# A change to a kernel

A Trainium2 kernel in raw Bass. Each change is traced through the code before it is run; then its result is given, and at the end why.

## The inputs

From the reference program:

~~~python
D_MODEL = 2048
BATCH = 1
SEQ = 256
DEPTH = 1
MIX_WIDTH = D_MODEL // 2
N_BRANCHES = 3
EPS = 1e-6
CHUNK = 128
GM_WIDTH = MIX_WIDTH
GM_GROUP_CH = 128
GM_GROUPS = GM_WIDTH // GM_GROUP_CH
S5_WIDTH = MIX_WIDTH
S5_GROUP_CH = 16
S5_GROUPS = S5_WIDTH // S5_GROUP_CH
S5_STATE = 64
DT_MIN = 1e-3
DT_MAX = 1e-1
SB_WIDTH = MIX_WIDTH
SB_HEAD_DIM = 128
SB_HEADS = SB_WIDTH // SB_HEAD_DIM
SB_BLOCK = 128
PROJ_COLS = 2 * GM_WIDTH + S5_WIDTH + 3 * SB_WIDTH + N_BRANCHES * D_MODEL
D_FF = 4 * D_MODEL
CHUNK_2 = 64
D_A = 768
K_A = 31
POOL_WINDOWS = (2, 4, 8, 16)
N_POOL_GROUPS = 4
POOL_GROUP = 128
D_B = N_POOL_GROUPS * POOL_GROUP
D_C = 768
K_C = 3
D_IN = 2 * D_A + D_B + 3 * D_C
N_BRANCH = 3
D_FF_2 = 4 * D_MODEL
_first_inputs = second_inputs
_narrow_inputs = second_inputs
_drawn_inputs = setup_inputs
def setup_inputs(seed=0):
    out = dict(first_inputs(seed))
    for name, value in second_inputs(seed + 1).items():
        if name != "x":
            out[name + "_2"] = value
    return out
def setup_inputs(seed=0):
    import zlib
    import numpy as np
    out = dict(_drawn_inputs(seed))
    spreads = {}
    factors = {'gm_norm_g': 3.339,
     's5_lambda_re': 64.0,
     's5_lambda_im': 30.184,
     's5_log_dt': 30.168,
     's5_b_re': 42.136,
     's5_b_im': 42.216,
     's5_c_re': 41.984,
     's5_c_im': 41.72,
     's5_b_glu': 29.852}
    for name, (base, spread) in spreads.items():
        noise = np.random.default_rng([zlib.crc32(name.encode()), seed]).standard_normal(out[name].shape)
        drawn = base * np.exp(spread * noise) if base else spread * noise
        out[name] = __import__('jax').numpy.asarray(drawn.astype(out[name].dtype))
    for name, factor in factors.items():
        out[name] = (out[name] * factor).astype(out[name].dtype)
    return out
~~~

## The kernel

This version passes the check below. Parts that the changes do not touch are left out, as marked.

~~~python
from contextlib import ExitStack
import numpy as np
import concourse.bass as bass
from concourse import mybir
F32 = mybir.dt.float32
F32R = mybir.dt.float32r
ALU = mybir.AluOpType
ACT = mybir.ActivationFunctionType
P = 128
D = 2048
L = 256
EPS = 1e-6
NRAW = 4
NSPL = 4
AHEAD = 2
POOL_W = (2, 4, 8, 16)
PI_DOWN = 3.1415925
VECS = ("norm1_g", "norm2_g", "g_mix_2", "g_mlp_2", "gm_b_s", "ln_g_a_2", "ln_b_a_2", "b_dw_a_2", "pool_scale_2", "final_g",
        "s5_d")
NVEC = 118
V_N1, V_N2, V_MIX, V_MLP, V_GB, V_LG, V_LB, V_DB, V_PS, V_FIN, V_SD = 0, 16, 32, 48, 64, 72, 78, 84, 90, 94, 110
def consts():
# ... lines 23 to 35 left out
def build(nc, a, out):
    ctx = ExitStack()
    def sem(name):
        return ctx.enter_context(nc.semaphore(name))
    def sb(name, shape, dt=F32, to=ctx):
        n = int(np.prod(shape[1:]))
        whole = -(-n // 32) * 32
        t = to.enter_context(nc.sbuf_tensor(name, [P, whole], dt))
        names = "abc"[:len(shape) - 1]
        return t[:, 0:n].rearrange(f"p ({' '.join(names)}) -> p {' '.join(names)}", **dict(zip(names, shape[1:])))
    def row(ap, n):
        return ap.rearrange("(a n) -> a n", a=1).to_broadcast([P, n])
# ... lines 48 to 51 left out
    def block(name, w, nk, c0, n=512):
        B[name] = len(plan)
        plan.append((w, nk, c0, n))
    def mlp_blocks(tag, wi, wo):
        for j in range(9):
            if j < 8:
                for b in range(2):
                    block(("h" + tag, j, b), wi, 16, 1024 * j + 512 * b)
            if j > 0:
                for c in range(4):
                    block(("o" + tag, j - 1, c), wo[1024 * (j - 1):1024 * j, :], 8, 512 * c)
# ... lines 63 to 103 left out
    NU = len(units)
    def first(*name):
        return U0[B[name]]
    def last(*name):
        return UE[B[name]]
    GATES = [(g, c) for g, cs in (("ga", range(4)), ("gb", range(3)), ("gc", range(4)), ("gb", (3,)), ("g2b", range(4)),
                                  ("g2c", range(4)), ("g2a", range(4))) for c in cs]
    GN = {g: n for n, g in enumerate(GATES)}
# ... lines 112 to 134 left out
    hid_turned, hid_hi, hid_lo = sem("hidden_turned"), sem("hidden_hi"), sem("hidden_lo")
    ld_hid = sem("ld_hidden")
    za_sig, ua_prod, pads = sem("glu2_sigmoid"), sem("glu2_product"), sem("pads")
    ca_tap, bn, bn_sqrt, ln_done, lg_sig, va_done = (sem("ca_" + n) for n in ("tap", "stats", "sqrt", "norm", "sigmoid", "silu"))
    zc_prod, cc_tap, vc_done = sem("cc_product"), sem("cc_tap"), sem("cc_out")
    pool_hi = sem("pool_hi")
    x5_done, y_out, y_out_a = sem("final_gain"), sem("final_out"), sem("final_out_scalar")
    X = sb("X", [P, 2, D])
    XTH, XTL = sb("XTH", [P, 16, L], F32R), sb("XTL", [P, 16, L], F32R)
    RAW = [sb(f"RAW{i}", [P, 2, 512]) for i in range(NRAW)]
    WH = [sb(f"WH{i}", [P, 2, 512], F32R) for i in range(NSPL)]
    WL = [sb(f"WL{i}", [P, 2, 512], F32R) for i in range(NSPL)]
    pre = ExitStack()
    BS = sb("BS", [P, 2, 1024], to=pre)
    ABT = sb("ABT", [P, 2, 8, P], to=pre)
    pre.close()
    YAH, YAL = sb("YAH", [P, 8, L], F32R), sb("YAL", [P, 8, L], F32R)
    CST = sb("CST", [P, 5 * P])
    VEC = sb("VEC", [P, NVEC])
    DWT = sb("DWT", [P, 6, 34])
    ST = sb("ST", [P, 160])
    GBP = sb("GBP", [P, 2, 512])
    GB = [GBP[:, i, :] for i in range(2)]
    PR = GBP[:, :, :].rearrange("p a n -> p (a n)")[:, 0:768].rearrange("p (k j) -> p k j", j=32)
    JK = sb("JK", [P, 512])
    IDENT, TRI, ONES = CST[:, 0:P], CST[:, P:2 * P], CST[:, 2 * P:3 * P]
    AFTER, BOUND = CST[:, 3 * P:4 * P], CST[:, 4 * P:5 * P]
    ACC = ctx.enter_context(nc.psum_tensor("ACC", [P, 4, 512], F32))
    TB = [ctx.enter_context(nc.psum_tensor(f"TB{i}", [P, 512], F32)) for i in range(4)]
    st_used = [0]
    def stat(n):
        st_used[0] += n
        return ST[:, st_used[0] - n:st_used[0]]
    def sum_stat(n):
        return stat(2 * n).rearrange("p (h c) -> p h c", h=2)
    SUMS = [sum_stat(2 if r == 1 else 4) for r in range(7)]
    TOT, RS = [stat(2) for _ in range(7)], [stat(2) for _ in range(7)]
    R_X0, R_V, R_1, R_2, R_3, R_4, R_5 = range(7)
    SQUARED = (8, 12, 20, 28, 36, 44, 52)
    WIDTH = (D, 1024, D, D, D, D, D)
    R23 = stat(2)
    gain_x2 = stat(16)
    BNS, MV, LRS = [stat(12) for _ in range(2)], [stat(2) for _ in range(2)], [stat(1) for _ in range(2)]
    def rooted_at(r):
        return 3 * r + 3
    one = ExitStack()
    UT = sb("UT", [P, 8, L], to=one)
    GR = sb("GR", [P, 4096], to=one)
    s5 = ExitStack()
    CT = sb("CT", [P, 2, 1024], to=s5)
    CA_ = sb("CAK", [P, 2, 1024], to=s5)
    SS = sb("SS", [P, 2, 32, P], to=s5)
    AP = sb("AP", [P, 3, 32, 8], to=s5)
    A1 = sb("A1", [P, 2, 32], to=s5)
    TMP = sb("TMP", [P, 2, 2, 512], to=s5)
    s5.close()
    QKV = sb("QKV", [P, 2, 3072], to=one)
    QT = sb("QT", [P, 8, L], to=one)
    KT = sb("KT", [P, 8, L], to=one)
    SG = sb("SG", [P, 2, D], to=one)
    BGL = sb("BGL", [P, 1024], to=one)
    one.close()
    VG = GR[:, 0:2048].rearrange("p (a n) -> p a n", a=2)
    WS = GR[:, 2048:3072].rearrange("p (g s) -> p g s", g=8)
    GMG = GR[:, 3072:4096]
    UG = [GR[:, 3072:4096].rearrange("p (a n) -> p a n", a=2), X[:, 1, 0:1024].rearrange("p (a n) -> p a n", a=2)]
    SGA = GR[:, :].rearrange("p (a n) -> p a n", a=2)
    pool = SS[:, :, :, :].rearrange("p a j t -> p (a j t)")
    XS = pool[:, 0:4096].rearrange("p (a n) -> p a n", a=2)
    XST = pool[:, 4096:8192].rearrange("p (k t) -> p k t", k=16)
    BT = X[:, 0, :].rearrange("p (a q s) -> p a q s", a=2, q=8)
    XIN = X[:, 1, :].rearrange("p (a n) -> p a n", a=2)
    UP = X[:, 1, :].rearrange("p (q n) -> p q n", q=8)
    K0 = JK[:, 0:256].rearrange("p (q c) -> p q c", q=8)
    HW = 384
    SCAN = 3 * 29
    ZSb, SPb = QKV[:, 0, 0:4 * HW], QKV[:, 1, 0:4 * HW]
    ABZ = [pool[:, 4096 + 1024 * i:5120 + 1024 * i] for i in range(4)]
    CTV, CAV = ([t[:, i, :].rearrange("p (j c) -> p j c", c=32) for i in range(2)] for t in (CT, CA_))
    m1 = ExitStack()
    YB, HB, XB, HT, YT = {}, {}, {}, {}, {}
    YB["1"] = sb("YBH1", [P, 8, L], F32R, m1), sb("YBL1", [P, 8, L], F32R, m1)
    HB["1"] = [sb(f"HB{i}1", [P, 2, 512], F32, m1) for i in range(2)]
    HT["1"], YT["1"] = sb("HT1", [P, 2, 4, P], F32, m1), sb("YT1", [P, 8, P], F32, m1)
    XB["1"] = sb("XBH1", [P, 16, L], F32R, m1), sb("XBL1", [P, 16, L], F32R, m1)
    m1.close()
    two = ExitStack()
    MG = sb("MG", [P, 2, D], to=two)
    ZA = MG[:, :, :].rearrange("p a n -> p (a n)")[:, 0:3072].rearrange("p (a n) -> p a n", a=2)
    ZB = MG[:, :, :].rearrange("p a n -> p (a n)")[:, 3072:4096].rearrange("p (a n) -> p a n", a=2)
    ZCb = sb("ZCb", [P, 2 * 2304], to=two)
    ZC = ZCb[:, :].rearrange("p (a n) -> p a n", a=2)
    SG2 = ZCb[:, 0:2 * D].rearrange("p (a n) -> p a n", a=2)
    UA = sb("UA", [P, 6, 30 + L], to=two)
    CA = sb("CA", [P, 6, L], to=two)
    VT = sb("VT", [P, 2, 768], to=two)
    PC = sb("PC", [P, 6, 2 + L], to=two)
    GBT = sb("GBT", [P, 6, L], to=two)
    PM = sb("PM", [P, 4, 2, L], to=two)
    PT = sb("PT", [P, 4, L], to=two)
    WG = sb("WG", [P, 4, P], to=two)
    WGC = sb("WGC", [P, 6, L], to=two)
    two.close()
    BG = VT[:, :, :].rearrange("p a n -> p (a n)")
    FG = ZCb[:, 0:D]
    m2 = ExitStack()
    FG2 = sb("FG2", [P, D], F32, m2)
    YB["2"] = sb("YBH2", [P, 8, L], F32R, m2), sb("YBL2", [P, 8, L], F32R, m2)
    HB["2"] = [sb(f"HB{i}2", [P, 2, 512], F32, m2) for i in range(2)]
    HT["2"], YT["2"] = sb("HT2", [P, 2, 4, P], F32, m2), sb("YT2", [P, 8, P], F32, m2)
    XB["2"] = sb("XBH2", [P, 16, L], F32R, m2), sb("XBL2", [P, 16, L], F32R, m2)
    m2.close()
    TBU, used = {}, [0] * 4
    def banks(task, n, of):
        for i in range(n):
            b = of[i % len(of)]
            used[b] += 1
            TBU[task, i] = (b, used[b])
    banks("ab", 4, (0, 1, 2, 3))
    banks("ut", 4, (0, 1, 2, 3))
    for r in range(4):
        banks(("bu", r), 4, (0, 1, 2, 3))
    banks("k0", 1, (0,))
    banks("gm0", 4, (2, 3))
    banks("gm1", 4, (2, 3))
    for n in range(4):
        banks(("y", n), 1, (n,))
    banks("glu", 4, (0, 1, 2, 3))
    banks("at_t", 8, (0, 1, 2, 3))
    for hg in range(2):
        banks(("at_z", hg), 4, (0, 1, 2, 3))
        banks(("at_c", hg), 4, (0, 1, 2, 3))
        banks(("at_o", hg), 2, (0, 1))
    for task in ("m1", "x1"):
        banks(task, 8, (0, 1, 2, 3))
    banks("x2", 8, (0, 1, 2, 3))
    banks("ua", 3, (0, 1))
    for task, n in (("gbt", 3), ("pc", 3), ("pm", 2), ("wg", 2)):
        banks(task, n, (2, 3))
    banks("ca", 4, (0, 1))
    banks("lg", 3, (0, 1))
    for task in ("m2", "x3"):
        banks(task, 8, (0, 1, 2, 3))
    YA0 = {"gm0": 0, "gm1": 2, ("at_o", 0): 4, ("at_o", 1): 6}
    HN = {(tag, j, b): 16 * n + 2 * j + b for n, tag in enumerate("12") for j in range(8) for b in range(2)}
    TX0 = {"m1": 0, "x1": 8, "x2": 16, "m2": 24, "x3": 32}
    PUT0 = {"gt": 0, "yb": 4, "yc2": 8, "ya2": 11}
    before, behind = [[] for _ in range(NU + 1)], [[] for _ in range(NU + 1)]
    def at(task, unit, steps=1, pace=1.0):
        for i in range(steps):
            behind[unit + int(i / pace)].append(task)
    def at_front(task, unit):
        before[unit].append(task)
    at_front("x_split", 0)
    at("x_split", 0, 7)
    at("s5_par", 7, 3)
    at("x_norm", 10, 5)
    at("s5_mat", 14, 8)
    at("ab", 22, 2)
    at("s5_out", 23, 6)
    at("ut", 25)
    for r in range(4):
        at(("bu", r), 27 + r)
    at("s5_out", 29, 6)
    at("k0", 36)
    at("scan", 35, 71, 0.79)
    for n in range(4):
        at(("y", n), 35 + int(71 / 0.79) + n // 2)
    at(("ev", "s5in"), 14)
    at(("ev", "s5in"), 15)
    for name in ("v", "u", "glu"):
        for c in range(2):
            at(("ev", name), last(name, c))
    for c in range(6):
        at(("ev", "qkv"), max(last("qkv", c), 128))
    at("gm_tril", 32)
    at("v_norm", 32, 3)
    at("gm0", 41, 4)
    at("gm1", 49, 4)
    at("s5_gelu", 128)
    at("gt", 129, 4)
    at("glu_gate", 177, 4)
    at("at_t", 181, 8)
    for hg in range(2):
        at(("at_z", hg), 189 + 9 * hg)
        at(("at_s", hg), 190 + 9 * hg, 4)
        at(("at_c", hg), 195 + 9 * hg)
        at(("at_e", hg), 196 + 9 * hg)
        at(("at_o", hg), 197 + 9 * hg)
# ... lines 324 to 328 left out
    for br in ("ba", "bc", "bb", "b2b", "b2c", "b2a"):
        for c in range(4):
            at_front(("branch", br), last(br, c) + (1 if (br, c) in (("bb", 3), ("b2a", 3)) else 2))
    for tag, br, w in (("m1", "bb", "wo1"), ("m2", "b2a", "wo2")):
        for c in range(4):
            at(("turn", tag), last(br, c) + 3, 2)
# ... lines 335 to 371 left out
    x0 = a["x"][0].rearrange("(h p) n -> p h n", p=P)
    o = out[0].rearrange("(h p) n -> h p n", p=P)
    bg1, bg2 = a["b_gate"][0], a["b_gate_2"][0].rearrange("(n d) -> n d", n=3)
    GBIAS = {"ga": bg1[0], "gb": bg1[1], "gc": bg1[2], "g2a": bg2[0], "g2b": bg2[1], "g2c": bg2[2]}
    def evicted(e, *name):
        b = B[name]
        e.wait_ge(acc[b % 2], b // 2 + 1)
    def multiplied(e, *name):
        e.wait_ge(mm, last(*name) + 1)
    def filled(e, *use):
        b, n = TBU[use]
        e.wait_ge(full[b], n)
        return TB[b]
    def emptied(e, *use):
        b, n = TBU[use]
        e.wait_ge(free[b], n)
    def freed(ins, *use):
        ins.then_inc(free[TBU[use][0]], 1)
    def by_tokens(y):
        return y.rearrange("p k (t i) -> p t k i", t=8)
    def run(e, stream, tasks):
        live = {name: make() for name, make in tasks.items()}
        for u in range(NU + 1):
            stream(u, lambda: [next(live[t], None) for t in before[u] if t in live])
            for t in behind[u]:
                if t in live:
                    next(live[t], None)
    blk = ctx.enter_context(nc.Block())
    @blk.sync
    def _(e):
        e.dma_start(VEC[:, :], a["vecs"]).then_inc(ld["vec"], 16)
        early = [(XST[:, 2 * k:2 * k + 2, :], a["x_t"][2 * P * k:2 * P * (k + 1), :].rearrange("(k p) t -> p k t", p=P), ld_xt[k])
                 for k in range(8)]
        early.append((PR[:, 0:3, :], a["s5_p"], ld["s5p"]))
        early += [(XS[:, :, 256 * k:256 * k + 256], x0[:, :, 256 * k:256 * k + 256], ld_x0[k]) for k in range(8)]
        early.append((CST[:, :], a["cst"], ld["cst"]))
        early += [(BS[:, k, :], a["s5_bs"][:, k, :], ld["s5bt"]) for k in range(2)]
        early += [(CT[:, k, :], a["s5_ct"][:, k, :], ld["s5c"]) for k in range(2)]
        early += [(X[:, 0, 512 * k:512 * k + 512], a["s5_bt"][:, 512 * k:512 * k + 512], ld["s5b"]) for k in range(4)]
        early.append((GMG, row(a["gm_norm_g"][0], 1024), ld["gmg"]))
        early += [(WS[:, 4 * k:4 * k + 4, :], a["gm_wt"][:, 4 * k:4 * k + 4, :], ld["gw"]) for k in range(2)]
        early.append((DWT[:, :, :], a["taps"], ld["dw"]))
        for u in range(NU):
            if u < len(early):
                dst, src, landed = early[u]
                e.dma_start(dst, src).then_inc(landed, 16)
            for n, (g, c) in enumerate(GATES):
                if u == first(g, c) + 6:
                    if n >= 2:
                        evicted(e, *GATES[n - 2])
                    else:
                        e.wait_ge(c_done, 6)
                    e.dma_start(GB[n % 2], row(GBIAS[g][512 * c:512 * c + 512], 512)).then_inc(ld_gb[n % 2], 16)
            if u == 132:
                for k in range(4):
                    emptied(e, ("y", k), 0)
                e.dma_start(BGL[:, :], row(a["s5_b_glu"][0], 1024)).then_inc(ld["bgl"], 16)
            if u == first("wo1", 0) + 10:
                filled(e, "m1", 6)
                filled(e, "m1", 7)
                e.dma_start(X[:, :, :], x0).then_inc(ld["x"], 16)
            if u == first("za", 0) + 6:
                multiplied(e, "o1", 7, 3)
                e.dma_start(FG, row(a["final_g"], D)).then_inc(ld["fg"], 16)
                e.dma_start(BG, row(a["b_glu_2"][0], 1536)).then_inc(ld["bglu2"], 16)
                e.dma_start(PM[:, :, :, :], a["pmat"]).then_inc(ld["pm"], 16)
                e.dma_start(WG[:, :, :], a["w_pool_grp_2"][0].rearrange("g c d -> c g d")).then_inc(ld["wgrp"], 16)
            if u == first("h2", 0, 0) + 10:
                filled(e, "m2", 7)
                e.wait_ge(mgv, 16)
                e.dma_start(FG2[:, :], row(a["g_final_2"], D)).then_inc(ld["fg2"], 16)
            for tag, j, q in HN:
                t = u - last("h" + tag, j, q) - 9
                if 0 <= t < 4:
                    hn = HN[tag, j, q]
                    if t == 0:
                        e.wait_ge(hid_turned, hn + 1)
                        if hn > 0:
                            e.wait_ge(hid_lo, hn)
                    for g in range(4):
                        e.dma_start(YT[tag][32 * g:32 * g + 32, :, :].rearrange("p (h t) n -> p h t n", h=2)[:, :, t, :],
                                    HT[tag][32 * t:32 * t + 32, :, g, :]).then_inc(ld_hid, 16)
            b, i = units[u]
            w, nk, c0, n = plan[b]
            if u >= NRAW:
                e.wait_ge(lo, u - NRAW + 1)
            e.dma_start(RAW[u % NRAW][:, :, 0:n], w[2 * i * P:(2 * i + 2) * P, c0:c0 + n].rearrange("(t p) n -> p t n", p=P)
                        ).then_inc(raw[u % NRAW], 16)
        for c in range(2):
            for half in range(2):
                if c == 0 and half == 1:
                    e.wait_ge(y_out_a, 1)
                else:
                    e.wait_ge(y_out, 1 if c == 0 else 2 + half)
                e.dma_start(o[half, :, 1024 * c:1024 * c + 1024], X[:, half, 1024 * c:1024 * c + 1024]).then_inc(stored, 16)
        e.wait_ge(stored, 64)
    @blk.tensor
    def _(e):
        def bank(*use):
            b, n = TBU[use]
            if n > 1:
                e.wait_ge(free[b], n - 1)
            return TB[b], full[b]
        def transposes(t, src, n=2):
            for m in range(n):
                for half in range(2):
                    ins = e.transpose(t[:, m * L + half * P:m * L + half * P + P], src(m, half), IDENT)
            return ins
        def operands(b, i):
            name = [k for k, v in B.items() if v == b][0]
            kind = name[0]
            if kind == "ba" and name[1] == 0:
                emptied(e, f"gm{i // 2}", 2 + i % 2)
            if kind == "bc" and name[1] == 0:
                emptied(e, ("at_o", i // 2), i % 2)
            if kind == "b2b" and name[1] == 0:
                emptied(e, "wg", i)
            if kind in ("glu", "bb", "b2c", "b2a") and name[1] == 0:
                e.wait_ge(put_lo, PUT0[{"glu": "gt", "bb": "yb", "b2c": "yc2", "b2a": "ya2"}[kind]] + i + 1)
            if kind in ("ba", "glu", "bc", "bb", "b2b", "b2c", "b2a"):
                return YAH, YAL
            if kind in ("o1", "o2"):
                j, tag = name[1], kind[1]
                if name[2] == 0 and i % 2 == 0:
                    e.wait_ge(hid_lo, HN[tag, j, i // 2] + 1)
                return YB[tag] if j % 2 else (YAH, YAL)
            if b == 0:
                e.wait_ge(x_lo, 2 * i + 2)
            for block_, task in ((("wo1", 0), "m1"), (("h1", 0, 0), "x1"), (("za", 0), "x2"), (("wo2", 0), "m2"), (("h2", 0, 0), "x3")):
                if name == block_:
                    emptied(e, task, i)
            return XB[kind[1]] if kind in ("h1", "h2") else (XTH, XTL)
        def stream(u, front):
            front()
            if u == NU:
                return
            b, i = units[u]
            w, nk, c0, n = plan[b]
            h, l = WH[u % NSPL], WL[u % NSPL]
            xh, xl = operands(b, i)
            if i == 0 and b >= 2:
                e.wait_ge(acc[b % 2], b // 2)
            e.wait_ge(lo, u + 1)
            for half in range(2):
                for t in range(2):
                    k = 2 * i + t
                    xs = slice(half * P, half * P + P)
                    for m, (p, q) in enumerate(((xh, h), (xh, l), (xl, h))):
                        ins = e.matmul(ACC[:, 2 * (b % 2) + half, 0:n], p[:, k, xs], q[:, t, 0:n],
                                       start=(k == 0 and m == 0), stop=(k == nk - 1 and m == 2))
            ins.then_inc(mm, 1)
        def ut():
            evicted(e, "s5in", 0)
            evicted(e, "s5in", 1)
            e.wait_ge(ld["cst"], 16)
            for k in range(4):
                t, done = bank("ut", k)
                transposes(t, lambda m, half: XIN[:, half, (2 * k + m) * P:(2 * k + m) * P + P]).then_inc(done, 1)
            yield
        def ab():
            e.wait_ge(ab_done, 2)
# ... lines 533 to 580 left out
                def out(lo_, hi_):
                    return slice(m * L + lo_, m * L + hi_)
# ... lines 583 to 613 left out
        def glu_gate():
            for k in range(4):
                if k == 0:
                    e.wait_ge(glu_sig, 2)
                t, done = bank("glu", k)
                transposes(t, lambda m, half: SG[:, half, (2 * k + m) * P:(2 * k + m) * P + P]).then_inc(done, 1)
                yield
# ... lines 621 to 629 left out
        def at_scores(hg):
            emptied(e, "at_t", 7)
            for hh in range(4):
                h = 4 * hg + hh
                t, done = bank(("at_z", hg), hh)
                e.matmul(t[:, 0:L], KT[:, h, 0:P], QT[:, h, :], start=True, stop=True)
                e.matmul(t[:, L:HW], KT[:, h, P:L], QT[:, h, P:L], start=True, stop=True).then_inc(done, 1)
            yield
# ... lines 638 to 660 left out
        def turn(task, src):
            for n in range(8):
                c, k = n // 2, 2 * (n % 2)
                if n % 2 == 0:
                    if task == "m1":
                        e.wait_ge(mgv, 4 + c + 1)
                    elif task == "m2":
                        e.wait_ge(mgv, 12 + c + 1)
                    else:
# ... lines 670 to 673 left out
        def plain_turn(task, src, ready):
            for k in range(3):
                if k == 0:
                    ready()
                t, done = bank(task, k)
                transposes(t, lambda m, half: src[:, half, (2 * k + m) * P:(2 * k + m) * P + P]).then_inc(done, 1)
                yield
# ... lines 681 to 720 left out
        for hg in range(2):
            tasks["at_z", hg] = lambda hg=hg: at_scores(hg)
            tasks["at_c", hg] = lambda hg=hg: at_after(hg)
            tasks["at_o", hg] = lambda hg=hg: at_out(hg)
        for task, src in (("m1", X), ("x1", X), ("x2", X), ("m2", MG), ("x3", X)):
            tasks["turn", task] = lambda task=task, src=src: turn(task, src)
        run(e, stream, tasks)
    @blk.scalar
    def _(e):
        def cut(u):
            b, i = units[u]
            n = plan[b][3]
            e.wait_ge(raw[u % NRAW], 16 * (u // NRAW + 1))
            if u >= NSPL:
                e.wait_ge(mm, u - NSPL + 1)
            e.activation(WH[u % NSPL][:, :, 0:n], RAW[u % NRAW][:, :, 0:n], ACT.Copy).then_inc(hi, 1)
        def stream(u, front):
            if u == 0:
                front()
            for v in range(0 if u == 0 else u + AHEAD, u + AHEAD + 1):
                if v < NU:
                    cut(v)
            if u > 0:
                front()
        squares_n = [0]
        def squares(src, r, c):
            for half in range(2):
                if squares_n[0]:
                    e.wait_ge(squared, squares_n[0])
                squares_n[0] += 1
                e.activation(JK[:, :], src[:, half, 512 * c:512 * c + 512], ACT.Square, accum_out=SUMS[r][:, half, c:c + 1]
                             ).then_inc(squared, 1)
        def root(r):
            e.wait_ge(rooted, 3 * r + 2)
            e.activation(TOT[r], TOT[r], ACT.Sqrt).then_inc(root_sqrt, 1)
        def pair(t, n=2):
            return t[:, 0:n * L].rearrange("p (m t) -> p m t", m=n)
        def x_split():
            e.wait_ge(ld["vec"], 16)
            for s in range(8):
                e.wait_ge(ld_xt[s], 16)
                for k in (2 * s, 2 * s + 1):
                    e.activation(XTH[:, k, :], XST[:, k, :], ACT.Copy, scale=VEC[:, V_N1 + k:V_N1 + k + 1]).then_inc(x_hi, 1)
                yield
        def x_norm():
            for c in range(4):
                e.wait_ge(ld_x0[2 * c], 16)
                e.wait_ge(ld_x0[2 * c + 1], 16)
                squares(XS, R_X0, c)
                yield
            root(R_X0)
            yield
# ... lines 773 to 794 left out
        def v_out():
            out = scaled_out("v", 2, lambda half, c: VG[:, half, 512 * c:512 * c + 512], ACT.Gelu_apprx_tanh, R_X0)
            for c in range(2):
                next(out)
                evicted(e, "v", c)
                squares(VG, R_V, c)
                yield
        def v_norm():
            root(R_V)
            yield
        def u_out():
            out = scaled_out("u", 2, lambda half, c: UG[c][:, half, :], ACT.Gelu_apprx_tanh, R_X0)
            e.wait_ge(vn_done, 2)
            for c in range(2):
                next(out)
                yield
        def ab():
            for k in range(4):
                t = filled(e, "ab", k)
                freed(e.activation(ABT[:, k // 2, 4 * (k % 2):4 * (k % 2) + 4, :], t[:, :].rearrange("p (q s) -> p q s", q=4), ACT.Copy),
                      "ab", k)
                if k % 2:
                    yield
# ... lines 818 to 828 left out
        def s5_bu(r):
            for i in range(4):
                t = filled(e, ("bu", r), i)
                dst = SS[:, :, :, :].rearrange("p a (q i) n -> p q i a n", i=4)[:, 2 * r:2 * r + 2, i]
                freed(e.activation(dst, t[:, :].rearrange("p (q a n) -> p q a n", q=2, a=2), ACT.Copy), ("bu", r), i)
            yield
        def k0():
            e.wait_ge(squared, SQUARED[R_V])
            t = filled(e, "k0", 0)
            freed(e.activation(K0, t[:, 0:256].rearrange("p (q c) -> p q c", q=8), ACT.Copy), "k0", 0)
            yield
        def gm_turn(c):
            yield
            yield
            for k in range(2):
                t = filled(e, f"gm{c}", 2 + k)
                kk = 4 * c + 2 * k
                e.activation(YAH[:, kk:kk + 2, :], pair(t), ACT.Copy).then_inc(ya_hi, 1)
                yield
        def place(task, src, n):
            for k in range(0, n, 2):
                e.activation(YAH[:, k:k + 2, :], src[:, k:k + 2, :], ACT.Copy).then_inc(put_hi, 1)
                yield
        def s5_gelu():
            for n in range(4):
                emptied(e, ("y", n), 0)
            e.activation(UT[:, :, :], UT[:, :, :], ACT.Gelu_apprx_tanh).then_inc(ug_done, 1)
            yield
        def gt():
            e.wait_ge(ug_done, 1)
            multiplied(e, "ba", 3)
            yield from place("gt", UT, 8)
        def glu_out():
            for c in range(2):
                sg = SG[:, :, 512 * c:512 * c + 512]
                evicted(e, "glu", c)
                e.activation(sg, sg, ACT.Sigmoid).then_inc(glu_sig, 1)
                yield
        def at_turn():
            for n in range(8):
                dst, h = (QT, KT)[n // 4], 2 * (n % 4)
                t = filled(e, "at_t", n)
                freed(e.activation(dst[:, h:h + 2, :], pair(t), ACT.Copy), "at_t", n)
                yield
        def at_scores(hg):
            if hg == 1:
                filled(e, ("at_o", 0), 1)
            for hh in range(4):
                t = filled(e, ("at_z", hg), hh)
                freed(e.activation(ZSb[:, hh * HW:hh * HW + HW], t[:, 0:HW], ACT.Copy, scale=128.0 ** -0.5), ("at_z", hg), hh)
            yield
        def at_soft(hg):
            emptied(e, ("at_z", hg), 3)
            e.activation(SPb, ZSb, ACT.Abs).then_inc(at_s, 1)
            yield
            e.wait_ge(at_s, 3 * hg + 1)
            e.activation(SPb, SPb, ACT.Exp, scale=-1.0).then_inc(at_s, 1)
            e.wait_ge(at_s, 3 * hg + 2)
            e.activation(SPb, SPb, ACT.Ln, bias=1.0).then_inc(at_s, 1)
            yield
        def at_exp(hg):
            emptied(e, ("at_c", hg), 3)
            e.activation(ZSb, ZSb, ACT.Exp).then_inc(at_e, 1)
            yield
        def at_out(hg):
            if hg == 0:
                multiplied(e, "glu", 1)
            for hp in range(2):
                t = filled(e, ("at_o", hg), hp)
                k = 4 * hg + 2 * hp
                e.activation(YAH[:, k:k + 2, :], pair(t), ACT.Copy).then_inc(ya_hi, 1)
            yield
        def yb():
            emptied(e, "glu", 3)
            multiplied(e, "bc", 3)
            yield from place("yb", UT, 8)
        def sigmoid(g, SGx):
            cs = [c for h, c in GATES if h == g]
            for c in cs:
                evicted(e, g, c)
                sg = SGx[:, :, 512 * c:512 * c + 512]
                e.activation(sg, sg, ACT.Sigmoid).then_inc(sig, 1)
                yield
        def turn(task, ready, gain, to=XTH):
            for n in range(8):
                if n == 0:
                    ready()
                    if task == "x2":
                        e.wait_ge(gx_done, 1)
                t = filled(e, task, n)
                if gain is None:
                    e.activation(to[:, 2 * n:2 * n + 2, :], pair(t), ACT.Copy).then_inc(tx_hi, 1)
                else:
                    for m in range(2):
                        ins = e.activation(to[:, 2 * n + m, :], t[:, m * L:m * L + L], ACT.Copy, scale=gain[:, 2 * n + m:2 * n + m + 1])
                    ins.then_inc(tx_hi, 1)
                yield
        def res_squares(w, r):
            for c in range(4):
                evicted(e, w, c)
                squares(X, r, c)
                yield
        def root_after(r):
            root(r)
            yield
        def hidden_out(tag, r):
            for j in range(8):
                for b in range(2):
                    hb, bl = HB[tag][b], B["h" + tag, j, b]
                    if j + b == 0:
                        e.wait_ge(rooted, rooted_at(r))
                    if j > 0:
                        e.wait_ge(hid_turned, HN[tag, j - 1, b] + 1)
                    multiplied(e, "h" + tag, j, b)
                    for half in range(2):
                        ins = e.activation(hb[:, half, :], ACC[:, 2 * (bl % 2) + half, :], ACT.Relu, scale=RS[r][:, half:half + 1])
                    ins.then_inc(acc[bl % 2], 1)
                    evicted(e, "h" + tag, j, b)
                    e.activation(hb[:, :, :], hb[:, :, :], ACT.Square).then_inc(hid, 1)
                    yield
        def hidden_split(tag):
            for j in range(8):
                for b in range(2):
                    hn, yh = HN[tag, j, b], YB[tag][0] if j % 2 else YAH
                    if j >= 2:
                        multiplied(e, "o" + tag, j - 2, 3)
                    elif j == 0:
                        multiplied(e, *{"1": ("bb", 3), "2": ("b2a", 3)}[tag])
                    e.wait_ge(ld_hid, 256 * (hn + 1))
                    e.activation(by_tokens(yh[:, 4 * b:4 * b + 4, :]), YT[tag].rearrange("p t (k i) -> p t k i", k=4),
                                 ACT.Copy).then_inc(hid_hi, 1)
                    yield
        def o_squares(tag, r):
            for n in range(28):
                yield
            for c in range(4):
                evicted(e, "o" + tag, 7, c)
                squares(X, r, c)
                yield
        def block1_end():
            yield
            e.wait_ge(xf_done, 2)
            for c in range(4):
                squares(X, R_3, c)
                yield
            root(R_3)
            yield
        def za_out():
            yield
            yield
            evicted(e, "za", 2)
            e.activation(ZA[:, :, 768:1536], ZA[:, :, 768:1536], ACT.Sigmoid).then_inc(za_sig, 1)
            yield
        def plain_turn(task, dst):
            for k in range(3):
                t = filled(e, task, k)
                freed(e.activation(dst[:, 2 * k:2 * k + 2, :], pair(t), ACT.Copy), task, k)
                yield
        def conv_back():
            evicted(e, "za", 2)
            for half in range(2):
                for q, (c0, n) in enumerate(((0, 4), (4, 2))):
                    t = filled(e, "ca", 2 * half + q)
                    freed(e.activation(VT[:, half, c0 * P:(c0 + n) * P], t[:, 0:n * P], ACT.Copy), "ca", 2 * half + q)
                yield
        def norm():
            for half in range(2):
                e.wait_ge(bn, 5 * half + 4)
                e.activation(LRS[half], LRS[half], ACT.Sqrt).then_inc(bn_sqrt, 1)
                yield
                yield
                yield
        def gain_back():
            for k in range(3):
                emptied(e, "lg", k)
                e.activation(UA[:, 2 * k:2 * k + 2, 0:L], CA[:, 2 * k:2 * k + 2, :], ACT.Sigmoid).then_inc(lg_sig, 1)
                yield
        def zc_out():
            e.wait_ge(xf_done, 2)
            for c in range(5):
                b, n = B["zc", c], plan[B["zc", c]][3]
                if c == 0:
                    e.wait_ge(r23_done, 1)
                multiplied(e, "zc", c)
                for half in range(2):
                    ins = e.activation(ZC[:, half, 512 * c:512 * c + n], ACC[:, 2 * (b % 2) + half, 0:n], ACT.Copy,
                                       scale=R23[:, half:half + 1])
                ins.then_inc(acc[b % 2], 1)
                yield
        def zb_out():
            b = B["zb", 0]
            multiplied(e, "zb", 0)
            for half in range(2):
                ins = e.activation(ZB[:, half, :], ACC[:, 2 * (b % 2) + half, :], ACT.Copy, scale=R23[:, half:half + 1])
            ins.then_inc(acc[b % 2], 1)
            yield
        def pool_means():
            for n in range(2):
                t = filled(e, "pm", n)
                freed(e.activation(PT[:, 2 * n:2 * n + 2, :], pair(t), ACT.Copy), "pm", n)
                yield
        def pool_groups():
            multiplied(e, "o1", 6, 3)
            for n in range(2):
                t = filled(e, "wg", n)
                for m in range(2):
                    g = 2 * n + m
                    e.activation(YAH[:, g, :], t[:, m * L:m * L + L], ACT.Copy, scale=VEC[:, V_PS + g:V_PS + g + 1]
                                 ).then_inc(pool_hi, 1)
                yield
        def place_c():
            e.wait_ge(vc_done, 1)
            multiplied(e, "b2b", 3)
            yield from place("yc2", GBT, 6)
        def place_a():
            e.wait_ge(va_done, 3)
            multiplied(e, "b2c", 3)
            yield from place("ya2", CA, 6)
        tasks = {"x_split": x_split, "x_norm": x_norm, "s5_par": s5_par, "ab": ab, "ut": ut, "k0": k0, "v_norm": v_norm, "s5_gelu": s5_gelu, "gt": gt,
# ... lines 1048 to 1050 left out
                 "gm0": lambda: gm_turn(0), "gm1": lambda: gm_turn(1), "at_t": at_turn, "yb": yb,
                 ("turn", "m1"): lambda: turn("m1", lambda: multiplied(e, "gb", 3), None),
                 ("turn", "x1"): lambda: turn("x1", lambda: e.wait_ge(mgv, 8), VEC[:, V_N2:V_N2 + 16], XB["1"][0]),
                 ("turn", "x2"): lambda: turn("x2", lambda: multiplied(e, "wo1", 3), gain_x2),
                 ("turn", "m2"): lambda: turn("m2", lambda: multiplied(e, "g2a", 3), None),
                 ("turn", "x3"): lambda: turn("x3", lambda: e.wait_ge(mgv, 16), VEC[:, V_MLP:V_MLP + 16], XB["2"][0]),
                 ("res", "wo1"): lambda: res_squares("wo1", R_1), ("res", "wo2"): lambda: res_squares("wo2", R_4),
# ... lines 1058 to 1065 left out
        def qkv_out():
            for n in range(4):
                emptied(e, ("y", n), 0)
            yield from scaled_out("qkv", 6, lambda half, c: QKV[:, half, 512 * c:512 * c + 512], ACT.Copy, R_X0)
# ... lines 1070 to 1085 left out
    def _(e):
        def cut(u):
            b, i = units[u]
            n = plan[b][3]
            r, h, l = (t[:, :, 0:n] for t in (RAW[u % NRAW], WH[u % NSPL], WL[u % NSPL]))
            e.wait_ge(hi, u + 1)
            e.tensor_tensor(l, r, h, ALU.subtract).then_inc(lo, 1)
        def stream(u, front):
            if u == 0:
                front()
            for v in range(0 if u == 0 else u + AHEAD, u + AHEAD + 1):
                if v < NU:
                    cut(v)
            if u > 0:
                front()
        def root_sum(r):
            e.wait_ge(squared, SQUARED[r])
            e.tensor_reduce(TOT[r], SUMS[r], mybir.AxisListType.X, ALU.add).then_inc(rooted, 1)
            e.wait_ge(rooted, 3 * r + 1)
            e.tensor_scalar(TOT[r], TOT[r], 1.0 / WIDTH[r], EPS, ALU.mult, ALU.add).then_inc(rooted, 1)
        def root_end(r):
            e.wait_ge(root_sqrt, r + 1)
            e.reciprocal(RS[r], TOT[r]).then_inc(rooted, 1)
        def pair(t, n=2):
            return t[:, 0:n * L].rearrange("p (m t) -> p m t", m=n)
        def x_split():
            for k in range(16):
                e.wait_ge(x_hi, k + 1)
                e.scalar_tensor_tensor(out=XTL[:, k, :], in0=XST[:, k, :], scalar=VEC[:, V_N1 + k:V_N1 + k + 1], in1=XTH[:, k, :],
                                       op0=ALU.mult, op1=ALU.subtract).then_inc(x_lo, 1)
                if k % 2:
                    yield
        def x_norm():
            for _ in range(4):
                yield
            root_sum(R_X0)
            root_end(R_X0)
            yield
        def pr(i):
            return PR[:, i, :]
        def s5_par():
            n = [0]
            def step(ins):
                n[0] += 1
                ins.then_inc(par_v, 1)
            def after(k):
                e.wait_ge(par_v, k)
            MAGIC = 12582912.0
# ... lines 1134 to 1339 left out
        def low_part(dst, h, copied, n, *use):
            t = TB[TBU[use][0]]
            e.wait_ge(copied, n)
            freed(e.tensor_tensor(dst, pair(t), h, ALU.subtract), *use)
        def place(task, src, n):
            for k in range(0, n, 2):
                e.wait_ge(put_hi, PUT0[task] + k // 2 + 1)
                e.tensor_tensor(YAL[:, k:k + 2, :], src[:, k:k + 2, :], YAH[:, k:k + 2, :], ALU.subtract).then_inc(put_lo, 1)
                yield
# ... lines 1349 to 1358 left out
        def glu_gate():
            for k in range(4):
                t = filled(e, "glu", k)
                if k == 0:
                    e.wait_ge(put_lo, PUT0["gt"] + 4)
                freed(e.tensor_tensor(UT[:, 2 * k:2 * k + 2, :], UT[:, 2 * k:2 * k + 2, :], pair(t), ALU.mult), "glu", k)
                yield
# ... lines 1366 to 1376 left out
        def at_weights(hg):
            e.wait_ge(at_k, 2 * hg + 2)
            for hh in range(4):
                t = filled(e, ("at_c", hg), hh)
                zs = ZSb[:, hh * HW:hh * HW + HW]
                freed(e.tensor_tensor(zs, zs, t[:, 0:HW], ALU.subtract), ("at_c", hg), hh)
            yield
        def at_out(hg):
            for hp in range(2):
                k = 4 * hg + 2 * hp
                low_part(YAL[:, k:k + 2, :], YAH[:, k:k + 2, :], ya_hi, YA0["at_o", hg] + hp + 1, ("at_o", hg), hp)
            yield
# ... lines 1389 to 1400 left out
                    e.wait_ge(mgv, 8 + c + 1)
                e.wait_ge(ld_gb[n % 2], 16 * (n // 2 + 1))
                multiplied(e, g, c)
                for half in range(2):
                    ins = e.scalar_tensor_tensor(out=SGx[:, half, 512 * c:512 * c + 512], in0=ACC[:, 2 * (b % 2) + half, :],
                                                 scalar=rs[:, half:half + 1], in1=GB[n % 2], op0=ALU.mult, op1=ALU.add)
                ins.then_inc(acc[b % 2], 1)
                yield
        def branch_first(br, g, SGx, M):
            for c in range(4):
                b, cs = B[br, c], slice(512 * c, 512 * c + 512)
                if br == "ba" and c == 0:
                    for i in range(4):
                        filled(e, ("bu", 3), i)
                if br == "b2b" and c == 0:
                    filled(e, "ua", 2)
                    filled(e, "pm", 1)
                e.wait_ge(sig, GN[g, c] + 1)
                multiplied(e, br, c)
                e.tensor_tensor(M[:, :, cs], ACC[:, 2 * (b % 2):2 * (b % 2) + 2, :], SGx[:, :, cs], ALU.mult).then_inc(acc[b % 2], 1)
                yield
        def branch_next(br, g, SGx, M, merged):
            for c in range(4):
                b, cs = B[br, c], slice(512 * c, 512 * c + 512)
                e.wait_ge(sig, GN[g, c] + 1)
                multiplied(e, br, c)
                e.tensor_tensor(SGx[:, :, cs], ACC[:, 2 * (b % 2):2 * (b % 2) + 2, :], SGx[:, :, cs], ALU.mult
                                ).then_inc(acc[b % 2], 1)
                evicted(e, br, c)
                if merged % 8:
                    e.wait_ge(mgv, merged - 4 + c + 1)
                e.tensor_tensor(M[:, :, cs], M[:, :, cs], SGx[:, :, cs], ALU.add).then_inc(mgv, 1)
                yield
        def turn(task, gain, to=(XTH, XTL)):
            for n in range(8):
                if gain is None:
                    low_part(to[1][:, 2 * n:2 * n + 2, :], to[0][:, 2 * n:2 * n + 2, :], tx_hi, TX0[task] + n + 1, task, n)
                else:
                    t = TB[TBU[task, n][0]]
                    e.wait_ge(tx_hi, TX0[task] + n + 1)
                    for m in range(2):
                        k = 2 * n + m
                        ins = e.scalar_tensor_tensor(out=to[1][:, k, :], in0=t[:, m * L:m * L + L], scalar=gain[:, k:k + 1],
                                                     in1=to[0][:, k, :], op0=ALU.mult, op1=ALU.subtract)
                    freed(ins, task, n)
                yield
        def residual(name, c):
            b, xv = B[name], X[:, :, 512 * c:512 * c + 512]
            multiplied(e, *name)
            e.tensor_tensor(xv, xv, ACC[:, 2 * (b % 2):2 * (b % 2) + 2, :], ALU.add).then_inc(acc[b % 2], 1)
        def res_out(w):
            if w == "wo1":
                e.wait_ge(ld["x"], 16)
            for c in range(4):
                residual((w, c), c)
                yield
        def root_after(r):
            root_sum(r)
            root_end(r)
            yield
        def o_out(tag):
            for j in range(8):
                for c in range(4):
                    residual(("o" + tag, j, c), c)
                    if tag == "2" and j == 7 and c < 2:
                        e.wait_ge(squared, SQUARED[R_4] + 2 * c + 2)
                        evicted(e, "o2", 7, c)
                        if c == 0:
                            e.wait_ge(ld["fg2"], 16)
                        cs = slice(512 * c, 512 * c + 512)
                        for half in range(2):
                            e.tensor_tensor(X[:, half, cs], X[:, half, cs], FG2[:, cs], ALU.mult).then_inc(x5_done, 1)
                    yield
        def hidden_turn(tag):
            for j in range(8):
                for b in range(2):
                    hn = HN[tag, j, b]
                    e.wait_ge(hid, hn + 1)
                    if hn > 0:
                        e.wait_ge(ld_hid, 256 * hn)
                    for half in range(2):
                        ins = e.transpose(HT[tag][:, half, :, :].rearrange("p g (k i) -> p k g i", k=4),
                                          HB[tag][b][:, half, :].rearrange("p (k g i) -> p k g i", k=4, g=4))
                    ins.then_inc(hid_turned, 1)
                    yield
        def hidden_split(tag):
            for j in range(8):
                for b in range(2):
                    hn = HN[tag, j, b]
                    yh, yl = YB[tag] if j % 2 else (YAH, YAL)
                    s = slice(4 * b, 4 * b + 4)
                    e.wait_ge(hid_hi, hn + 1)
                    e.tensor_tensor(by_tokens(yl[:, s, :]), YT[tag].rearrange("p t (k i) -> p t k i", k=4), by_tokens(yh[:, s, :]),
                                    ALU.subtract).then_inc(hid_lo, 1)
                    yield
        def block1_end():
            e.wait_ge(ld["fg"], 16)
            e.wait_ge(rooted, rooted_at(R_2))
            filled(e, "x2", 6)
            filled(e, "x2", 7)
            for half in range(2):
                e.scalar_tensor_tensor(out=X[:, half, :], in0=X[:, half, :], scalar=RS[R_2][:, half:half + 1], in1=FG,
                                       op0=ALU.mult, op1=ALU.mult).then_inc(xf_done, 1)
            yield
            for _ in range(4):
                yield
            root_sum(R_3)
            root_end(R_3)
            e.wait_ge(rooted, rooted_at(R_3))
            e.tensor_tensor(R23, RS[R_3], RS[R_2], ALU.mult).then_inc(r23_done, 1)
            yield
        def za_out():
            e.wait_ge(ld["bglu2"], 16)
            e.wait_ge(r23_done, 1)
            for c in range(3):
                b = B["za", c]
                multiplied(e, "za", c)
                for half in range(2):
                    ins = e.scalar_tensor_tensor(out=ZA[:, half, 512 * c:512 * c + 512], in0=ACC[:, 2 * (b % 2) + half, :],
                                                 scalar=R23[:, half:half + 1], in1=BG[:, 512 * c:512 * c + 512],
                                                 op0=ALU.mult, op1=ALU.add)
                ins.then_inc(acc[b % 2], 1)
                yield
            yield from za_product()
        def za_product():
            e.wait_ge(za_sig, 1)
            e.tensor_tensor(ZA[:, :, 0:768], ZA[:, :, 0:768], ZA[:, :, 768:1536], ALU.mult).then_inc(ua_prod, 1)
            yield
        def zc_out():
            for _ in range(4):
                yield
            for c in range(1, 5):
                evicted(e, "zc", c)
            e.tensor_tensor(ZC[:, :, 768:1536], ZC[:, :, 768:1536], ZC[:, :, 1536:2304], ALU.mult).then_inc(zc_prod, 1)
            yield
        def conv_c_out():
            e.wait_ge(cc_tap, 18)
            emptied(e, "gbt", 2)
            emptied(e, "gbt", 1)
            e.tensor_tensor(GBT[:, :, :], GBT[:, :, :], WGC[:, :, :], ALU.mult).then_inc(vc_done, 1)
            yield
        def taps():
            e.wait_ge(ld["dw"], 16)
            e.wait_ge(pads, 2)
            for k in range(3):
                emptied(e, "ua", k)
            for k in range(31):
                for c in range(6):
                    tap = DWT[:, c, k:k + 1]
                    if k == 0:
                        e.tensor_scalar(CA[:, c, :], UA[:, c, 0:L], tap, VEC[:, V_DB + c:V_DB + c + 1], ALU.mult, ALU.add
                                        ).then_inc(ca_tap, 1)
                    else:
                        e.wait_ge(ca_tap, 6 * (k - 1) + c + 1)
                        e.scalar_tensor_tensor(out=CA[:, c, :], in0=UA[:, c, k:k + L], scalar=tap, in1=CA[:, c, :],
                                               op0=ALU.mult, op1=ALU.add).then_inc(ca_tap, 1)
                    if c % 2:
                        yield
        def norm():
            for half in range(2):
                emptied(e, "ca", 2 * half)
                emptied(e, "ca", 2 * half + 1)
# ... lines 1563 to 1613 left out
        tasks = {"x_split": x_split, "x_norm": x_norm, "s5_par": s5_par, "s5_mat": s5_mat, "s5_out": s5_out, "scan": s5_scan, "v_norm": v_norm,
# ... lines 1615 to 1621 left out
                 ("branch", "b2a"): lambda: branch_next("b2a", "g2a", SG2, MG, 12),
                 ("turn", "m1"): lambda: turn("m1", None), ("turn", "x1"): lambda: turn("x1", VEC[:, V_N2:V_N2 + 16], XB["1"]),
                 ("turn", "x2"): lambda: turn("x2", gain_x2), ("turn", "m2"): lambda: turn("m2", None),
                 ("turn", "x3"): lambda: turn("x3", VEC[:, V_MLP:V_MLP + 16], XB["2"]),
                 ("res", "wo1"): lambda: res_out("wo1"), ("res", "wo2"): lambda: res_out("wo2"),
# ... lines 1627 to 1648 left out
        for half in range(2):
# ... lines 1650 to 1654 left out
        def stream(u, front):
            front()
        def gm_tril():
            e.wait_ge(ld["gw"], 32)
            e.affine_select(out=WS, in_=WS, compare_op=ALU.is_ge, fill=0.0, base=0, pattern=[[0, 8], [1, P]],
                            channel_multiplier=-1).then_inc(ws_done, 1)
            yield
        def pad():
            multiplied(e, "o1", 7, 3)
            e.memset(UA[:, :, 0:30], 0.0).then_inc(pads, 1)
            e.memset(PC[:, :, 0:2], 0.0).then_inc(pads, 1)
            yield
# ... lines 1667 to 1669 left out
_INS = ["x", "w_in", "b_gate", "gm_norm_g", "s5_w_glu", "s5_b_glu", "w_branch", "w_out",
# ... lines 1671 to 1697 left out
def kernel(**inputs):
# ... lines 1699 to 1706 left out
    for name in _INS + list(placed):
        v = _np.ascontiguousarray(placed[name] if name in placed else inputs[name])
        arrays[f"in_{name}_dram"] = v
        aps[name] = nc.dram_tensor(f"in_{name}_dram", v.shape, _mybir.dt.from_np(v.dtype), kind="ExternalInput").ap()
    out = nc.dram_tensor("out_0_dram", (1, L, D), F32, kind="ExternalOutput").ap()
# ... lines 1712 to 1715 left out
~~~

## The check

Each version is built for the chip and then run in the instruction-level simulator with its race detector on. The run must end, and the outputs must be finite and agree with the reference within bounds. A version can fail by a data race, a semaphore race, a deadlock, NaN or inf, wrong values, a read of memory that it has not written, or a refusal by the build. The simulator fills memory that was never written with NaN and refuses most reads of bytes that still belong to an earlier tile. The race detector takes semaphore waits and drains, with what follows from them, as order. Queue order serves between TensorE's matmuls and transposes, except in the row-tile case below; on another engine it does not order a compute instruction's write after an earlier compute instruction's read, whatever the distance. It also counts as data races, when nothing orders them, two engines on one PSUM bank and 32-partition quadrant, reads included; two matmuls from different row tiles of one tiling mode into one bank and quadrant; and two Pool instructions in which different Q7 cores both read or both write the same 16 partitions, the cores being counted from each operand's start partition. A wait on an engine's compute instruction covers its earlier compute instructions. Most reads of SBUF or PSUM bytes last written under another tensor's name are refused, padding included.

## Change 1, to the kernel above

~~~diff
--- before.py
+++ after.py
@@ -215,7 +215,7 @@
     YB, HB, XB, HT, YT = {}, {}, {}, {}, {}
     YB["1"] = sb("YBH1", [P, 8, L], F32R, m1), sb("YBL1", [P, 8, L], F32R, m1)
     HB["1"] = [sb(f"HB{i}1", [P, 2, 512], F32, m1) for i in range(2)]
-    HT["1"], YT["1"] = sb("HT1", [P, 2, 4, P], F32, m1), sb("YT1", [P, 8, P], F32, m1)
+    HT["1"], YT["1"] = sb("HT1", [P, 4, 2, P], F32, m1), sb("YT1", [P, 8, P], F32, m1)
     XB["1"] = sb("XBH1", [P, 16, L], F32R, m1), sb("XBL1", [P, 16, L], F32R, m1)
     m1.close()
     two = ExitStack()
@@ -241,7 +241,7 @@
     FG2 = sb("FG2", [P, D], F32, m2)
     YB["2"] = sb("YBH2", [P, 8, L], F32R, m2), sb("YBL2", [P, 8, L], F32R, m2)
     HB["2"] = [sb(f"HB{i}2", [P, 2, 512], F32, m2) for i in range(2)]
-    HT["2"], YT["2"] = sb("HT2", [P, 2, 4, P], F32, m2), sb("YT2", [P, 8, P], F32, m2)
+    HT["2"], YT["2"] = sb("HT2", [P, 4, 2, P], F32, m2), sb("YT2", [P, 8, P], F32, m2)
     XB["2"] = sb("XBH2", [P, 16, L], F32R, m2), sb("XBL2", [P, 16, L], F32R, m2)
     m2.close()
     TBU, used = {}, [0] * 4
@@ -448,9 +448,8 @@
                         e.wait_ge(hid_turned, hn + 1)
                         if hn > 0:
                             e.wait_ge(hid_lo, hn)
-                    for g in range(4):
-                        e.dma_start(YT[tag][32 * g:32 * g + 32, :, :].rearrange("p (h t) n -> p h t n", h=2)[:, :, t, :],
-                                    HT[tag][32 * t:32 * t + 32, :, g, :]).then_inc(ld_hid, 16)
+                    e.dma_start(YT[tag].rearrange("p (h t) n -> p h t n", h=2)[:, :, t, :],
+                                HT[tag][32 * t:32 * t + 32, :, :, :]).then_inc(ld_hid, 16)
             b, i = units[u]
             w, nk, c0, n = plan[b]
             if u >= NRAW:
@@ -954,7 +953,7 @@
                         multiplied(e, "o" + tag, j - 2, 3)
                     elif j == 0:
                         multiplied(e, *{"1": ("bb", 3), "2": ("b2a", 3)}[tag])
-                    e.wait_ge(ld_hid, 256 * (hn + 1))
+                    e.wait_ge(ld_hid, 64 * (hn + 1))
                     e.activation(by_tokens(yh[:, 4 * b:4 * b + 4, :]), YT[tag].rearrange("p t (k i) -> p t k i", k=4),
                                  ACT.Copy).then_inc(hid_hi, 1)
                     yield
@@ -1477,10 +1476,10 @@
                     hn = HN[tag, j, b]
                     e.wait_ge(hid, hn + 1)
                     if hn > 0:
-                        e.wait_ge(ld_hid, 256 * hn)
+                        e.wait_ge(ld_hid, 64 * hn)
                     for half in range(2):
-                        ins = e.transpose(HT[tag][:, half, :, :].rearrange("p g (k i) -> p k g i", k=4),
-                                          HB[tag][b][:, half, :].rearrange("p (k g i) -> p k g i", k=4, g=4))
+                        ins = e.transpose(HT[tag][:, :, half, :].rearrange("p g (k i) -> p k g i", k=4),
+                                          HB[tag][b][:, half, :].rearrange("p (k j g) -> p k g j", k=4, g=4))
                     ins.then_inc(hid_turned, 1)
                     yield
         def hidden_split(tag):
~~~

### Trace

1. The diff, hunk by hunk.
   - `HT["1"]` goes from `[P, 2, 4, P]` to `[P, 4, 2, P]`. `YT["1"]` is unchanged.
   - The same for `HT["2"]`.
   - Sync engine: four DMAs per `t`, each on 32 destination partitions, become one DMA on 128 destination partitions. It still increments `ld_hid` by 16.
   - Scalar `hidden_split`: the wait goes from `256 * (hn + 1)` to `64 * (hn + 1)`.
   - Vector `hidden_turn`: the wait goes from `256 * hn` to `64 * hn`. The output view of `HT` is indexed `[:, :, half, :]`, and the input view of `HB` goes from `(k g i)` to `(k j g)`.

2. Allocation. `sb` computes n = 4*2*128 = 1024, a multiple of 32, exactly as for 2*4*128. Each `HT` still takes 4096 bytes per partition in the same place of its stack, so nothing after it moves. The names are unchanged, and the `YB`, `XB` and `YT` addresses stay put.

3. What did the old chain produce? `HB` at partition 32t+a and half h holds token 128h+32t+a. Its column is 128k+32g+i. The Vector transpose works in 32x32 blocks and visits them in the order of the views. So `HT[32t+i, h, g, 32k+a]` = `HB[32t+a, h, 128k+32g+i]`. The DMA moved partition 32t+i to partition 32g+i of `YT`, slot 4h+t. Partition 32g+i of k-tile k therefore held channel 128k+32g+i, which pairs with the weight rows loaded by `(t p) n -> p t n`.

4. The new transpose. The input view `"p (k j g) -> p k g j"` with k=4 and g=4 gives j=32, since 4*32*4 = 512. Its element steps are k 128, g 1, j 4.
   The output view of `HT[:, :, half, :]` is `p k g i`, with steps k 32, g 256, i 1. Both shapes are [128, 4, 4, 32].
   Block (k, g) reads columns 128k+4j+g for j = 0..31. The result is `HT[32t+j, g, h, 32k+a]` = `HB[32t+a, h, 128k+4j+g]`.
   - First block, k=0 g=0: columns 0, 4, ..., 124.
   - Middle, k=2 g=1: columns 257, 261, ..., 381.
   - Last, k=3 g=3: columns 387, ..., 511.
   
   All 512 columns are covered once. The 16 output blocks of one half start at 256g+128h+32k, and the two halves fill all 1024 words without overlap.

5. Is the strided input legal? It is fp32 in SBUF with a partition dimension and three free dimensions, and every start is a multiple of 4 bytes. The old output already had the same number of dimensions with a non-mergeable order, so the block walk already followed a view. Only the 16-byte innermost step is new. It touches a different SBUF line on each access, which the Trainium skill's SBUF page treats as a speed cost, not an error. Input and output both span partitions 0-127, so quadrants do not differ.

6. The new DMA. The source `HT[32t:32t+32, :, :, :]` has shape [32, 4, 2, 128]. The destination view `p (h t) n -> p h t n`, taken at `t`, has shape [128, 2, 128]. Both hold 32768 elements.
   Walked in order, source (j, g, h, n) has flat index 1024j+256g+128h+n. Destination (p, h, n) has 256p+128h+n. Hence p = 4j+g.
   - j=0, g=0 lands on partition 0.
   - j=17, g=2 lands on partition 70.
   - j=31, g=3 lands on partition 127.
   
   So `YT[4j+g, 4h+t, 32k+a]` = `HB[32t+a, h, 128k+4j+g]`. Partition p holds channel 128k+p at token 128h+32t+a, the same content as step 3. The interleaved input view and the g-major `HT` match each other.

7. Does that DMA step partitions outside dim 0? The Trainium skill's DMA page warns that later dims stay inside the partition row. The source has partitions in dim 0 (32 of them), and g, h, n step 256, 128, 1 inside the row of 1024. The destination has 128 partitions in dim 0, with h and n stepping 512 and 1 inside its row. Neither printed pattern breaks that rule.
   The two shapes differ, however. Whether the builder takes unequal shapes with equal counts is not settled by any printed line. The same page picks k as a common divisor of each side's slowest dim, so those dims need not be equal: 32 and 128 give k = 16. It also records DRAM to DRAM copies with dims split differently. That supports acceptance but does not prove it for SBUF to SBUF.
   Each copy has few descriptors per engine, far below 65,535. No cast occurs, F32 to F32.

8. Counts on `ld_hid`. Each `hn` now issues four DMAs (t = 0..3) of 16, which is 64.
   - hn=0: Scalar waits for 64.
   - hn=1: Vector waits for 64 before overwriting `HT`, and Scalar then waits for 128.
   - hn=15: 960 and 1024.
   - hn=16, the first of tag "2": Vector waits for 1024.
   - hn=31: 1984 and 2048.
   
   Both printed waits changed together. Any unseen use of `ld_hid` stays unjudged.

9. Can increments of two different `hn` mix and meet a wait early? The first DMA of `hn` follows `e.wait_ge(hid_turned, hn + 1)`. The Vector instruction behind that value follows `ld_hid` at 64*hn. So every earlier DMA has landed before a later one issues. At each waited value the total is the full sum of all issued copies, never a partial mix. The four copies of one `hn` share the semaphore, but nothing waits inside the group.

10. Are the four copies of one `hn` disjoint? They write slots t and 4+t of `YT`: {0,4}, {1,5}, {2,6}, {3,7}. They read partition bands 0-31 through 96-127 of `HT`. No overlap occurs, so missing order among them does no harm.
    Issue placement is also unchanged: blocks h have 8 units, so consecutive `hn` in a pair start 8 units apart, while t covers 4 units.

11. Write after read on `YT`. The copies for hn>0 follow `e.wait_ge(hid_lo, hn)`. The Vector subtract behind it reads `YT` and had waited for `hid_hi`, so the Scalar read is also finished. The t=0 wait blocks the sync queue, and t=1..3 issue after it. A copy now writes all 128 partitions at t=0, where the old four did the same together, so the guard covers the same bytes.

12. Reads of `HT` by DMA. `ins.then_inc(hid_turned, 1)` sits on the half=1 transpose, and a wait on it covers half=0. The copy reads both halves and all g, all written by those two instructions under the same name. `HB` rewriting still waits for `hid_turned`, and the new input view reads no byte outside `HB[tag][b][:, half, :]`.

13. Weighing. No printed step yields a race, stall, stale read or wrong channel order. The riskiest new access is the 32-partition to 128-partition copy. Its data order closes through p = 4j+g against `(k j g)`, and its lifetime through `64 * hn` and `hid_lo`. What remains is a builder objection to unequal shapes or to the strided transpose input. The forecast is that the version passes.

Verdict before the run: it passes the check (chance of passing: 77 in 100).

### Result

The version passed the check.

## Why change 1 passed

A near version deadlocked:

~~~text
DeadlockException: Deadlock detected!
simulate(): machine quiescent with 54 timeline(s) still parked — deadlock:
  core 0 I-18266: parked on SemWait { wait: SyncWait { sync_type: semaphore, id: 186, ant_name: Some("ld_hidden"), wait_mode: sem_ge_imm, wait_value: Some(256), wait_reg: None }, receive_overhead_ns: 8 }
  core 0 I-22234: parked on SemWait { wait: SyncWait { sync_type: semaphore, id: 186, ant_name: Some("ld_hidden"), wait_mode: sem_ge_imm, wait_value: Some(256), wait_reg: None }, receive_overhead_ns: 7 }
[cut]
~~~

From that version to this one (the hunks that bear on the fault; 2 others are left out):

~~~diff
--- before.py
+++ after.py
@@ -449,5 +449,6 @@
                         if hn > 0:
                             e.wait_ge(hid_lo, hn)
-                    e.dma_start(YT[tag][:, 2 * t:2 * t + 2, :], HT[tag][32 * t:32 * t + 32, :, :, :].rearrange("j g h n -> j g h n")).then_inc(ld_hid, 16)
+                    e.dma_start(YT[tag].rearrange("p (h t) n -> p h t n", h=2)[:, :, t, :],
+                                HT[tag][32 * t:32 * t + 32, :, :, :]).then_inc(ld_hid, 16)
             b, i = units[u]
             w, nk, c0, n = plan[b]
@@ -953,5 +954,5 @@
                     elif j == 0:
                         multiplied(e, *{"1": ("bb", 3), "2": ("b2a", 3)}[tag])
-                    e.wait_ge(ld_hid, 256 * (hn + 1))
+                    e.wait_ge(ld_hid, 64 * (hn + 1))
                     e.activation(by_tokens(yh[:, 4 * b:4 * b + 4, :]), YT[tag].rearrange("p t (k i) -> p t k i", k=4),
                                  ACT.Copy).then_inc(hid_hi, 1)
@@ -1476,8 +1477,8 @@
                     e.wait_ge(hid, hn + 1)
                     if hn > 0:
-                        e.wait_ge(ld_hid, 256 * hn)
+                        e.wait_ge(ld_hid, 64 * hn)
                     for half in range(2):
-                        ins = e.transpose(HT[tag][:, half, :, :].rearrange("p g (k i) -> p k g i", k=4),
-                                          HB[tag][b][:, half, :].rearrange("p (k g i) -> p k g i", k=4, g=4))
+                        ins = e.transpose(HT[tag][:, :, half, :].rearrange("p g (k i) -> p k g i", k=4),
+                                          HB[tag][b][:, half, :].rearrange("p (k j g) -> p k g j", k=4, g=4))
                     ins.then_inc(hid_turned, 1)
                     yield
~~~

The easiest place to break is the completion count. Each `hn` now issues four `dma_start` calls, one per `t` in `if 0 <= t < 4`. Each adds 16 to `ld_hid`, so an `hn` gives 64, where the starting kernel's sixteen copies gave 256. The rule comes from the code: a `wait_ge` must not ask for more than the copies that can issue while it still waits can supply.

The near version already had one copy per `t` but kept `256 * (hn + 1)` and `256 * hn`. Its message shows two waits on `ld_hidden`, both at 256. They are likely Scalar `hidden_split` at `hn` = 0 and Vector `hidden_turn` at `hn` = 1. The count stops at 64, because the next copies need `e.wait_ge(hid_turned, hn + 1)`, which Vector never reaches. Here `64 * (hn + 1)` and `64 * hn` match the supply. In the starting kernel the four-way `g` loop made 256 right.

The values hold because the views agree. `(k j g)` puts channel 128k+4j+g in `HT` row 32t+j, group g, and the copy of [32, 4, 2, 128] into [128, 2, 128] lands it on partition 4j+g, slot 4h+t. The near copy used slots `2 * t:2 * t + 2`, which would misplace tokens; that effect was not run.

The trace in hindsight. The forecast was right. Step 8 decided it: 64 per `hn`, with both printed waits changed together, up to 2048 at `hn` = 31. Steps 4 and 6 settled the channel order through p = 4j+g, and steps 9 to 12 the reuse of `HT`, `YT` and `HB`. Step 7 left open whether the builder takes unequal shapes of equal count, and step 5 rested legality of the strided transpose input partly on the old view; the pass settles both for the build and the simulator. Behaviour on a chip was not run.

To carry over. When several DMAs on one semaphore are merged, recount the increments per trip and check every wait on that semaphore. Then flatten source and destination by hand, together with the views that fill the source, to see that the merged copy leaves each channel and token where the split copies did.
